# A change to a kernel

A Trainium2 kernel in Tile for eight cores. Each change is traced through the code before it is run; then its result is given, and at the end why.

## The inputs

From the reference program:

~~~python
D_MODEL = 1024
BATCH = 1
SEQ = 512
DEPTH = 1
N_META = 16
BLOCK_Q = 128
RMS_EPS = 1e-6
MLA_HEADS = 16
MLA_Q_RANK = 256
MLA_KV_RANK = 128
MLA_NOPE_DIM = 64
MLA_ROPE_DIM = 32
MLA_V_DIM = 64
MLA_WIDTH = MLA_HEADS * MLA_V_DIM
MLA_SCALE = 1.0 / math.sqrt(MLA_NOPE_DIM + MLA_ROPE_DIM)
ROPE_THETA = 10000.0
FOX_HEADS = 16
FOX_HEAD_DIM = 64
FOX_WIDTH = FOX_HEADS * FOX_HEAD_DIM
FOX_SCALE = 1.0 / math.sqrt(FOX_HEAD_DIM)
IN_SPLITS = (MLA_Q_RANK, MLA_KV_RANK, MLA_ROPE_DIM, MLA_WIDTH,
             FOX_WIDTH, FOX_WIDTH, FOX_WIDTH, FOX_HEADS, FOX_WIDTH,
             D_MODEL, D_MODEL)
IN_WIDTH = sum(IN_SPLITS)
kernel_name = 'hybrid_mla_fox_gated_merge'
_drawn_inputs = setup_float32
def setup_float32(seed: int = 0) -> dict:
    key = jax.random.key(0)
    ks = jax.random.split(key, 13)
    f32 = jnp.float32
    def gain(k, n):
        return 1.0 + 0.1 * jax.random.normal(k, (DEPTH, n), f32)
    def dense(k, fan_in, fan_out):
        return jax.random.normal(k, (DEPTH, fan_in, fan_out), f32) * fan_in ** -0.5
    return {
        'x': jax.random.normal(ks[0], (BATCH, SEQ, D_MODEL), f32),
        'meta_tokens': jax.random.normal(ks[1], (N_META, D_MODEL), f32),
        'pre_norm_g': gain(ks[2], D_MODEL),
        'w_in': dense(ks[3], D_MODEL, IN_WIDTH),
        'fox_forget_b': jax.random.uniform(ks[4], (DEPTH, FOX_HEADS), f32, 1.0, 4.0),
        'mla_q_norm_g': gain(ks[5], MLA_Q_RANK),
        'mla_kv_norm_g': gain(ks[6], MLA_KV_RANK),
        'w_uq': dense(ks[7], MLA_Q_RANK, MLA_HEADS * (MLA_NOPE_DIM + MLA_ROPE_DIM)),
        'w_ukv': dense(ks[8], MLA_KV_RANK, MLA_HEADS * (MLA_NOPE_DIM + MLA_V_DIM)),
        'w_br_mla': dense(ks[9], MLA_WIDTH, D_MODEL),
        'w_br_fox': dense(ks[10], FOX_WIDTH, D_MODEL),
        'w_out': dense(ks[11], D_MODEL, D_MODEL),
        'post_norm_g': gain(ks[12], D_MODEL),
    }
def setup_float32(seed=0):
    import zlib
    import numpy as np
    out = dict(_drawn_inputs(seed))
    spreads = {}
    factors = {}
    for name, (base, spread) in spreads.items():
        noise = np.random.default_rng([zlib.crc32(name.encode()), seed]).standard_normal(out[name].shape)
        drawn = base * np.exp(spread * noise) if base else spread * noise
        out[name] = __import__('jax').numpy.asarray(drawn.astype(out[name].dtype))
    for name, factor in factors.items():
        out[name] = (out[name] * factor).astype(out[name].dtype)
    return out
def setup_inputs():
    return {k: jnp.asarray(v).astype(jnp.bfloat16) for k, v in setup_float32(0).items()}
~~~

## The kernel

This version passes the check below. Parts that the changes do not touch are left out, as marked.

~~~python
import math
import ml_dtypes
import numpy as np
from concourse import bass, mybir
BF = mybir.dt.bfloat16
F32 = mybir.dt.float32
ACT = mybir.ActivationFunctionType
ALU = mybir.AluOpType
AX = mybir.AxisListType
D = 1024
NM = 16
S = 512
L = S + NM
EPS = 1e-6
MLA_SCALE = 1.0 / math.sqrt(96.0)
FOX_SCALE = 0.125
O_LAT, O_ZM, O_FQ, O_FK, O_FV, O_F, O_ZF, O_G = 0, 416, 1440, 2464, 3488, 4512, 4528, 5552
G8 = [list(range(8))]
# ... lines 19 to 26 left out
def _rope_tables():
    half = 16
    inv = 10000.0 ** (-np.arange(half, dtype=np.float64) / half)
    ang = np.arange(L, dtype=np.float64)[:, None] * inv[None, :]
    c, s = np.cos(ang), np.sin(ang)
    ktab = np.concatenate([c, c, -s, s], axis=1).astype(np.float32)
    cq = np.concatenate([c.T, c.T], 0)[:, NM:]
    sq = np.concatenate([-s.T, s.T], 0)[:, NM:]
    qtab = np.concatenate([cq, sq, cq, sq], 0).astype(ml_dtypes.bfloat16)
    return ktab, qtab
def kernel(tc, ins, outs):
    nc = tc.nc
    PE, DVE, SC, GP, SP = nc.tensor, nc.vector, nc.scalar, nc.gpsimd, nc.sync
    out = outs[0]
    x, meta, w_in = ins["x"], ins["meta_tokens"], ins["w_in"]
# ... lines 42 to 44 left out
    with tc.block(schedule_with_timeline_sim=True):
        with (
            tc.sbuf_pool(name="sb", bufs=1) as sb,
            tc.sbuf_pool(name="wk", bufs=2) as wk,
            tc.psum_pool(name="ps", bufs=2) as ps,
        ):
            def T(shape, dt, name):
                return sb.tile(shape, dt, name=name)
            def pbf(name, tag):
                return ps.tile([128, 1024], BF, name=name, tag=tag, bufs=2)
            def pf(name, tag):
                return ps.tile([128, 512], F32, name=name, tag=tag, bufs=2)
            def behind(ins, other):
                tc.add_manual_dep(ins.ins, other.ins.name,
                                  mybir.DependencyInfo(mybir.DependencyClass.NoSync, mybir.DependencyReason.DATA),
                                  reason="issue order")
            def after(ins, other):
                tc.add_manual_dep(ins.ins, other.ins.name,
# ... lines 63 to 66 left out
            for b in range(4):
                SP.dma_start(out=xb[b][:], in_=x[0, 128 * b:128 * (b + 1), :])
                if b == 1:
                    SP.dma_start(out=gl[0:8, :], in_=ins["pre_norm_g"][0, :].rearrange("(k p) -> k p", p=128))
# ... lines 71 to 78 left out
            SP.dma_start(out=gl[8:10, :], in_=ins["mla_q_norm_g"][0, :].rearrange("(k p) -> k p", p=128))
            SP.dma_start(out=gl[10:11, :], in_=ins["mla_kv_norm_g"][:, :])
            ktab = T([80, 64], F32, "ktab")
            SP.dma_start(out=ktab[64:80, :], in_=ktab_d[0:NM, :])
            SP.dma_start(out=ktab[0:64, :], in_=ktab_d[bass.ds(pid * 64 + NM, 64), :])
            fb = T([128, 2], BF, "fb")
            SP.dma_start(out=fb[:], in_=ins["fox_forget_b"][0:1, :].broadcast_to([128, 2]))
# ... lines 86 to 91 left out
            wfk, _ = wload("wfk", O_FK, 128)
            wfq, _ = wload("wfq", O_FQ, 128)
            wuq_r = T([128, 2, 192], BF, "wuq_r")
            SP.dma_start(out=wuq_r[:], in_=ins["w_uq"][0].rearrange("(k p) n -> p k n", p=128))
            wukv = T([128, 2, 128], BF, "wukv")
            for w in range(2):
                SP.dma_start(out=wukv[:, w, :].rearrange("p (h c) -> p h c", h=2),
                             in_=ins["w_ukv"][0].rearrange("p (h w c) -> p h w c", h=2, w=2)[:, :, w, :])
            qtab = T([128, S], BF, "qtab")
            SP.dma_start(out=qtab[:], in_=qtab_d[:, :])
            held = []
            wz = T([128, 8, 256], BF, "wz")
            held.append(SP.dma_start(out=wz[:, :, 128:256], in_=w_v[:, :, bass.ds(pid * 128 + O_ZF, 128)]))
            held.append(SP.dma_start(out=wz[:, :, 0:128], in_=w_v[:, :, bass.ds(pid * 128 + O_ZM, 128)]))
            wg, d = wload("wg", O_G, 256)
            held.append(d)
            wbr = {}
            for nm in ("w_br_mla", "w_br_fox", "w_out"):
                wbr[nm] = T([128, 8, D], BF, nm)
                v = ins[nm][0].rearrange("(k p) n -> p k n", p=128)
                for h in range(4):
                    held.append(SP.dma_start(out=wbr[nm][:, 2 * h:2 * h + 2, :], in_=v[:, 2 * h:2 * h + 2, :]))
            wout = wbr["w_out"]
            gbc = T([128, 512], BF, "gbc")
            xr = T([128, 512], BF, "xr")
            for h in range(2):
                held.append(SP.dma_start(out=gbc[64 * h:64 * h + 64, :],
                            in_=ins["post_norm_g"][0:1, 512 * h:512 * h + 512].broadcast_to([64, 512])))
# ... lines 120 to 123 left out
            SC.preload_act_table_set("natural_log_exp_and_others")
            ident = T([128, 128], BF, "ident")
            DVE.memset(ident[:], 1.0)
            GP.affine_select(out=ident[:], in_=ident[:], pattern=[[1, 128]], compare_op=ALU.is_equal, fill=0.0,
                             base=0, channel_multiplier=-1)
            W = T([128, 384], F32, "W")
            DVE.memset(W[:], 1.0)
            GP.affine_select(out=W[:], in_=W[:], pattern=[[1, 384]], compare_op=ALU.is_equal, fill=0.0,
                             base=-128, channel_multiplier=-1)
# ... lines 133 to 136 left out
            gp = pbf("gp", "mm")
            PE.transpose(gp[:, 0:8], gl[0:8, :], ident[0:8, 0:8])
            DVE.tensor_copy(out=gT[:, 0:8], in_=gp[:, 0:8])
            def power(name, src, n, c):
                t = T([128, c], F32, name + "l")
                SC.activation(out=t[0:n, :], in_=src, func=ACT.Ln)
                r = T([128, c], F32, name)
                SC.activation(out=r[0:n, :], in_=t[0:n, :], func=ACT.Exp, scale=-0.5)
                return r
            uT = T([128, 8, L], BF, "uT")
            uo = T([128, 8, 80], BF, "uo")
            for pr in range(2):
                for hf in range(2):
                    tp = pbf(f"tp{pr}{hf}", "w" if pr == 0 else "s")
                    for kk in range(4):
                        k = 4 * hf + kk
                        for b in range(2):
                            PE.transpose(tp[:, 256 * kk + 128 * b:256 * kk + 128 * b + 128],
                                         xb[2 * pr + b][:, 128 * k:128 * k + 128], ident[:])
                    c0 = NM + 256 * pr
                    for kk in range(4):
                        k = 4 * hf + kk
                        if kk < 2 or (kk == 2 and hf == 0):
                            lastD = DVE.tensor_scalar(out=uT[:, k, c0:c0 + 256], in0=tp[:, 256 * kk:256 * kk + 256],
                                              scalar1=gT[:, k:k + 1], scalar2=None, op0=ALU.mult)
                        else:
                            lastA = SC.activation(out=uT[:, k, c0:c0 + 256], in_=tp[:, 256 * kk:256 * kk + 256], func=ACT.Copy,
                                          scale=gT[:, k:k + 1])
            tp = pbf("tpo", "mm")
            for k in range(8):
                PE.transpose(tp[:, 80 * k:80 * k + 80], xo[0:80, 128 * k:128 * k + 128], ident[0:80, 0:80])
            lastD = DVE.tensor_tensor(out=uo[:], in0=tp[:, 0:640].rearrange("p (k t) -> p k t", k=8),
                              in1=gT[:, 0:8].unsqueeze(2).to_broadcast([128, 8, 80]), op=ALU.mult)
            GP.tensor_copy(out=uT[:, :, 0:NM], in_=uo[:, :, 64:80])
            sqa = T([128, D], BF, "sqa")
            sqd = T([128, D], BF, "sqd")
            for b, src, n in ((1, xb[0], 128), (2, xb[1], 128), (6, xo, 80), (3, xb[2], 128), (4, xb[3], 128)):
                if b in (1, 6, 3):
                    d = SC.activation(out=sqa[0:n, :], in_=src[0:n, :], func=ACT.Square, accum_out=ss[0:n, b:b + 1])
                    if b == 3:
                        behind(d, lastA)
                else:
                    d = DVE.scalar_tensor_tensor(out=sqd[0:n, :], in0=src[0:n, :], scalar=1.0, in1=src[0:n, :],
                                                 op0=ALU.mult, op1=ALU.mult, accum_out=ss[0:n, b:b + 1])
                    behind(d, lastD)
            mcol = T([128, 7], F32, "mcol")
            DVE.tensor_scalar(out=mcol[:], in0=ss[:], scalar1=1.0 / D, scalar2=EPS, op0=ALU.mult, op1=ALU.add)
# ... lines 184 to 186 left out
            rcol = r5[:, 1:5]
            mo = T([80, 2], F32, "mo")
            meps = T([80, 1], F32, "meps")
            DVE.tensor_scalar(out=meps[:], in0=mcol[0:80, 6:7], scalar1=EPS, scalar2=None, op0=ALU.mult)
            tri = T([128, L], BF, "tri")
            DVE.memset(tri[:].bitcast(F32), ONES2)
            GP.affine_select(out=tri[:], in_=tri[:], pattern=[[1, L]], compare_op=ALU.is_ge, fill=0.0,
                             base=0, channel_multiplier=-1)
            pair = T([128, 2, 64], F32, "pair")
            DVE.tensor_tensor(out=pair[:], in0=W[:, 128:192].unsqueeze(1).to_broadcast([128, 2, 64]),
                              in1=W[:, 192:256].unsqueeze(1).to_broadcast([128, 2, 64]), op=ALU.add)
            epst = T([128, 1], F32, "epst")
            DVE.memset(epst[:], EPS)
            KF = [T([128, L], BF, f"KF{h}") for h in range(2)]
            QF = [T([128, S], BF, f"QF{h}") for h in range(2)]
            KM = [T([128, L], BF, f"KM{h}") for h in range(2)]
            QM = [T([128, S], BF, f"QM{h}") for h in range(2)]
            VF = T([128, 5, 2, 65], BF, "VF")
            VM = T([128, 5, 2, 65], BF, "VM")
            LF = T([128, 5, 65], BF, "LF")
            PT = {(br, h): T([128, 6 * S], BF, f"P{br}{h}") for br in "fm" for h in range(2)}
            P = {k: t[:, 0:5 * S].rearrange("p (k c) -> p k c", k=5) for k, t in PT.items()}
            own0 = [(0, 64), (64, 128)]
            aug = [(64, 128), (0, 64)]
            for h in range(2):
                a, b = aug[h]
                DVE.memset(KF[h][a:b, :].bitcast(F32), ONES2)
                DVE.memset(QF[h][a:b, :], 0.0)
            DVE.memset(VF[:, :, :, 64:65], 2.0)
            DVE.memset(VM[:, :, :, 64:65], 2.0)
            DVE.memset(LF[:], 0.0)
            lat = pf("lat", "o")
            for k in range(8):
                PE.matmul(lat[0:80, 0:416], lhsT=uo[:, k, :], rhs=wlat[:, k, :], start=k == 0, stop=k == 7)
            lsq = wk.tile([128, 256], BF, name="lsq", tag="lsq", bufs=1)
            sq_ = T([80, 2], F32, "lss")
            SC.activation(out=lsq[0:80, :], in_=lat[0:80, 0:256], func=ACT.Square, accum_out=sq_[:, 0:1])
            SC.activation(out=lsq[0:80, 0:128], in_=lat[0:80, 256:384], func=ACT.Square, accum_out=sq_[:, 1:2])
            for j, n in ((0, 256), (1, 128)):
                DVE.scalar_tensor_tensor(out=mo[:, j:j + 1], in0=sq_[:, j:j + 1], scalar=1.0 / n, in1=meps[:],
                                         op0=ALU.mult, op1=ALU.add)
            ro = power("ro", mo[:], 80, 2)
            ln = T([80, 512], BF, "ln")
            DVE.tensor_scalar(out=ln[:, 0:256], in0=lat[0:80, 0:256], scalar1=ro[0:80, 0:1], scalar2=None, op0=ALU.mult)
            DVE.tensor_scalar(out=ln[:, 256:384], in0=lat[0:80, 256:384], scalar1=ro[0:80, 1:2], scalar2=None, op0=ALU.mult)
            kt1 = T([80, 32], F32, "kt1")
            kt2 = T([80, 32], F32, "kt2")
            DVE.scalar_tensor_tensor(out=kt1[:], in0=lat[0:80, 384:416], scalar=r5[0:80, 6:7], in1=ktab[:, 0:32], op0=ALU.mult,
                                     op1=ALU.mult)
            DVE.scalar_tensor_tensor(out=kt2[:, 0:16], in0=lat[0:80, 400:416], scalar=r5[0:80, 6:7], in1=ktab[:, 32:48], op0=ALU.mult,
                                     op1=ALU.mult)
            DVE.scalar_tensor_tensor(out=kt2[:, 16:32], in0=lat[0:80, 384:400], scalar=r5[0:80, 6:7], in1=ktab[:, 48:64], op0=ALU.mult,
                                     op1=ALU.mult)
            DVE.tensor_tensor(out=ln[:, 384:512].rearrange("p (r c) -> p r c", r=4),
                              in0=kt1[:].unsqueeze(1).to_broadcast([80, 4, 32]),
                              in1=kt2[:].unsqueeze(1).to_broadcast([80, 4, 32]), op=ALU.add)
            gp2 = pbf("gp2", "mm")
            PE.transpose(gp2[:, 0:11], gl[:], ident[0:11, 0:11])
            DVE.tensor_copy(out=gT[:, 8:11], in_=gp2[:, 8:11])
            tpl = pbf("tpl", "mm")
            for c in range(4):
                PE.transpose(tpl[:, 80 * c:80 * c + 80], ln[:, 128 * c:128 * c + 128], ident[0:80, 0:80])
            lat_tx = T([128, 4, 64], BF, "lat_tx")
            lat_m = T([128, 4, NM], BF, "lat_m")
            tv = tpl[:, 0:320].rearrange("p (c t) -> p c t", c=4)
            DVE.tensor_tensor(out=lat_tx[:, 0:3, :], in0=tv[:, 0:3, 0:64],
                              in1=gT[:, 8:11].unsqueeze(2).to_broadcast([128, 3, 64]), op=ALU.mult)
            lt = DVE.tensor_copy(out=lat_tx[:, 3, :], in_=tv[:, 3, 0:64])
            for d in held[0:3]:
                after(d, lt)
            DVE.tensor_tensor(out=lat_m[:, 0:3, :], in0=tv[:, 0:3, 64:80],
                              in1=gT[:, 8:11].unsqueeze(2).to_broadcast([128, 3, NM]), op=ALU.mult)
            DVE.tensor_copy(out=lat_m[:, 3, :], in_=tv[:, 3, 64:80])
            lat_rx = T([128, 8, 256], BF, "lat_rx")
            with tc.collective(replica_groups=G8, shared_outs=[lat_rx[:]], sems=1, stream="lat") as cc:
                (rs_,) = cc.sems
                inc = cc.remote_dma_broadcast_einops(lat_rx[:], lat_tx[:].rearrange("p c t -> p (c t)"), remote_sem=rs_,
                                                     repeat="R p f -> S p R f")
                cc.wait_inc(rs_, inc, acquire=[lat_rx[:]])
            lrx = lat_rx[:].rearrange("p r (c t) -> p r c t", c=4)
            R = T([128, L], F32, "R")
            rps0 = pf("rps0", "s")
            rps1 = pf("rps1", "o")
            for b in range(4):
                PE.matmul(rps0[:, 128 * b:128 * b + 128], lhsT=r5[:, b + 1:b + 2].to_broadcast([128, 128]), rhs=identf,
                          start=True, stop=True)
            PE.matmul(rps1[:, 0:NM], lhsT=r5[0:80, 6:7].to_broadcast([80, 128]), rhs=W[0:80, 192:208], start=True,
                      stop=True)
            PE.matmul(rps1[:, 64:69], lhsT=W[:, 112:240], rhs=r5[:, 1:6], start=True, stop=False)
            PE.matmul(rps1[:, 64:69], lhsT=W[:, 240:368], rhs=r5[:, 0:5], start=False, stop=False)
            PE.matmul(rps1[:, 64:65], lhsT=W[0:80, 192:320], rhs=r5[0:80, 6:7], start=False, stop=True)
            rp = T([128, 5], F32, "rp")
            DVE.tensor_copy(out=rp[:], in_=rps1[:, 64:69])
            DVE.tensor_copy(out=R[:, 0:NM], in_=rps1[:, 0:NM])
            SC.copy(out=R[:, NM:L], in_=rps0[:])
            rhalf = T([128, 4], F32, "rhalf")
            DVE.tensor_scalar(out=rhalf[:], in0=rcol[:], scalar1=0.5, scalar2=None, op0=ALU.mult)
            fl = T([128, 5, 2], F32, "fl")
            DVE.memset(fl[:, 4, :], 0.0)
            for g in range(2):
                vps = pf(f"vps{g}", "mm")
                kts = (0, 1, 2) if g == 0 else (3, 4)
                for j, kt in enumerate(kts):
                    n = 128 if kt < 4 else 16
                    for k in range(8):
                        PE.matmul(vps[0:n, 130 * j:130 * j + 130], lhsT=uT[:, k, 128 * kt:128 * kt + n], rhs=wfv[:, k, :],
                                  start=k == 0, stop=k == 7)
                for j, kt in enumerate(kts):
                    n = 128 if kt < 4 else 16
                    vv = vps[0:n, 130 * j:130 * j + 128].rearrange("p (h c) -> p h c", h=2)
                    DVE.scalar_tensor_tensor(out=fl[0:n, kt, :], in0=vps[0:n, 130 * j + 128:130 * j + 130],
                                             scalar=rp[0:n, kt:kt + 1], in1=fb[0:n, :], op0=ALU.mult, op1=ALU.add)
                    SC.activation(out=VF[0:n, kt, :, 0:64], in_=vv, func=ACT.Copy, scale=rp[0:n, kt:kt + 1])
            wuq = T([128, 2, 2, 128], BF, "wuq")
            for dst, src, h in (((0, 64), 0, 0), ((64, 96), 64, 0), ((96, 112), 80, 0), ((112, 128), 64, 0),
# ... lines 302 to 307 stand in the diff
            for h in range(2):
# ... lines 309 to 353 stand in the diff
            SC.activation(out=ab[:], in_=ab[:], func=ACT.Exp, scale=-1.0)
            SC.activation(out=ab[:], in_=ab[:], func=ACT.Ln, bias=1.0)
            lf = T([128, 10], F32, "lf")
            DVE.scalar_tensor_tensor(out=lf[:], in0=flf, scalar=0.0, in1=ab[:], op0=ALU.min, op1=ALU.subtract)
            lfv = lf[:].rearrange("p (a b) -> p a b", b=2)
            lh = T([128, 5, 4], BF, "lh")
            DVE.tensor_copy(out=lh[:, :, 0:2], in_=lfv)
# ... lines 361 to 366 stand in the diff
                n = 128 if kt < 4 else 16
# ... lines 368 to 482 stand in the diff
            u2 = T([128, 8, 64], F32, "u2")
            mT = T([128, 8, 64], BF, "mT")
            for br, w, off, u in (("m", wbr["w_br_mla"], 0, u1), ("f", wbr["w_br_fox"], 8, u2)):
                for hf in range(2):
                    yv = ybranch(br, w, hf)
                    a, b = 4 * hf, 4 * hf + 4
                    DVE.scalar_tensor_tensor(out=u[:, a:b, :], in0=grx[:, off + a:off + b, :], scalar=1.0, in1=yv,
                                             op0=ALU.add, op1=ALU.mult)
                    if br == "f":
                        DVE.tensor_tensor(out=mT[:, a:b, :], in0=u1[:, a:b, :], in1=u2[:, a:b, :], op=ALU.add)
# ... lines 493 to 499 stand in the diff
            SC.activation(out=sqx[:], in_=xp[:], func=ACT.Square, scale=0.5, accum_out=fss[:])
# ... lines 501 to 507 stand in the diff
            SC.activation(out=rr[:], in_=rl[:], func=ACT.Exp, scale=-0.5)
            ftx = T([128, 512], BF, "ftx")
            frx = [T([128, 8, 256], BF, f"frx{q}") for q in range(2)]
            for q in range(2):
                c = slice(256 * q, 256 * q + 256)
                DVE.scalar_tensor_tensor(out=ftx[:, c], in0=mg[:, c], scalar=rr[:], in1=xr[:, c], op0=ALU.mult,
                                         op1=ALU.add)
                with tc.collective(replica_groups=G8, shared_outs=[frx[q][:]], sems=1, stream=f"fin{q}") as cc:
                    (rs_,) = cc.sems
                    inc = cc.remote_dma_broadcast_einops(frx[q][:], ftx[:, c], remote_sem=rs_, repeat="R p f -> S p R f")
                    cc.wait_inc(rs_, inc, acquire=[frx[q][:]])
                for h in range(2):
                    c0 = 512 * h + 256 * q
                    SP.dma_start(out=out[0, :, c0:c0 + 256].rearrange("(r t) c -> t r c", t=64),
                                 in_=frx[q][64 * h:64 * h + 64, :, :])
~~~

## The check

Each version is built for the chip and then run in the instruction-level simulator with its race detector on. The run must end, and the outputs must be finite and agree with the reference within bounds. A version can fail by a data race, a semaphore race, a deadlock, NaN or inf, wrong values, a read of memory that it has not written, or a refusal by the build. The simulator fills memory that was never written with NaN and refuses most reads of bytes that still belong to an earlier tile. Tile gives a tile its slot at its first write; tiles of one tag take their slots in the order in which the code first writes them, while other ready work may be reordered; a deadlock over slots is found when the kernel is built.

## Change 1, to the kernel above

~~~diff
--- before.py
+++ after.py
@@ -302,6 +302,13 @@
                                 ((0, 32), 160, 1), ((32, 48), 176, 1), ((48, 64), 160, 1), ((64, 128), 96, 1)):
                 n = dst[1] - dst[0]
                 GP.tensor_copy(out=wuq[:, :, h, dst[0]:dst[1]], in_=wuq_r[:, :, src:src + n])
+            last = [None]
+            def chain(ins):
+                if last[0] is not None:
+                    behind(ins, last[0])
+                last[0] = ins
+            def M(*a, **k):
+                chain(PE.matmul(*a, **k))
             ckv = T([128, L], BF, "ckv")
             GP.tensor_copy(out=ckv[:, 0:NM], in_=lat_m[:, 2, :])
             DVE.tensor_copy(out=ckv[:, NM:L].rearrange("p (r t) -> p r t", r=8), in_=lrx[:, :, 2, :])
@@ -309,45 +316,6 @@
                 a, b = aug[h]
                 GP.tensor_copy(out=KM[h][a:b, 0:NM], in_=lat_m[a:b, 3, :])
                 GP.tensor_copy(out=KM[h][a:b, NM:L].rearrange("p (r t) -> p r t", r=8), in_=lrx[a:b, :, 3, :])
-            knp = pf("knp", "mm")
-            knm = pf("knm", "mm")
-            wk_n = wukv[:, 0, :]
-            PE.matmul(knp[:], lhsT=wk_n, rhs=ckv[:, NM:L], start=True, stop=True)
-            PE.matmul(knm[:, 0:NM], lhsT=wk_n, rhs=ckv[:, 0:NM], start=True, stop=True)
-            for h in range(2):
-                a, b = own0[h]
-                DVE.tensor_copy(out=KM[h][a:b, NM:L], in_=knp[a:b, :])
-                DVE.tensor_copy(out=KM[h][a:b, 0:NM], in_=knm[a:b, 0:NM])
-            for h in range(2):
-                qp = pf(f"qp{h}", "mm")
-                for c in range(2):
-                    PE.matmul(qp[:], lhsT=wuq[:, c, h, :], rhs=lrx[:, :, c, :], start=c == 0, stop=c == 1)
-                a, b = own0[h]
-                SC.copy(out=QM[h][a:b, :], in_=qp[a:b, :])
-                a, b = aug[h]
-                DVE.tensor_tensor(out=QM[h][a:b, :], in0=qp[a:b, :], in1=qtab[a:b, :], op=ALU.mult)
-            vmp = pf("vmp", "mm")
-            vmt = pf("vmt", "mm")
-            for kt in range(5):
-                n = 128 if kt < 4 else 16
-                dst = vmp[:, 128 * kt:128 * kt + 128] if kt < 4 else vmt[0:n, 0:128]
-                PE.matmul(dst, lhsT=ckv[:, 128 * kt:128 * kt + n], rhs=wukv[:, 1, :], start=True, stop=True)
-            DVE.tensor_copy(out=VM[:, 0:4, :, 0:64], in_=vmp[:].rearrange("p (k h c) -> p k h c", k=4, h=2))
-            DVE.tensor_copy(out=VM[0:16, 4, :, 0:64], in_=vmt[0:16, 0:128].rearrange("p (h c) -> p h c", h=2))
-            kps = pf("kps", "w")
-            kpm = pf("kpm", "s")
-            for k in range(8):
-                PE.matmul(kps[:], lhsT=wfk[:, k, :], rhs=uT[:, k, NM:L], start=k == 0, stop=k == 7)
-            for k in range(8):
-                PE.matmul(kpm[:, 0:NM], lhsT=wfk[:, k, :], rhs=uT[:, k, 0:NM], start=k == 0, stop=k == 7)
-            qps = pf("qps", "w")
-            for k in range(8):
-                PE.matmul(qps[:], lhsT=wfq[:, k, :], rhs=uT[:, k, NM:L], start=k == 0, stop=k == 7)
-            for h in range(2):
-                a, b = own0[h]
-                DVE.tensor_tensor(out=KF[h][a:b, NM:L], in0=kps[a:b, :], in1=R[a:b, NM:L], op=ALU.mult)
-                DVE.tensor_tensor(out=KF[h][a:b, 0:NM], in0=kpm[a:b, 0:NM], in1=R[a:b, 0:NM], op=ALU.mult)
-                DVE.tensor_tensor(out=QF[h][a:b, :], in0=qps[a:b, :], in1=R[a:b, NM:L], op=ALU.mult)
             flf = fl[:].rearrange("p a b -> p (a b)")
             ab = T([128, 10], F32, "ab")
             SC.activation(out=ab[:], in_=flf, func=ACT.Abs)
@@ -361,6 +329,146 @@
             DVE.tensor_tensor(out=lh[:, :, 2:4], in0=lfv, in1=lh[:, :, 0:2], op=ALU.subtract)
             DVE.tensor_copy(out=LF[:, :, 64:65], in_=lfv[:, :, 0:1])
             DVE.tensor_copy(out=LF[:, :, 0:1], in_=lfv[:, :, 1:2])
+            kps = pf("kps", "w")
+            small = pf("small", "s")
+            knp = pf("knp", "o")
+            for k in range(8):
+                M(kps[:], lhsT=wfk[:, k, :], rhs=uT[:, k, NM:L], start=k == 0, stop=k == 7)
+            for k in range(8):
+                M(small[:, 0:NM], lhsT=wfk[:, k, :], rhs=uT[:, k, 0:NM], start=k == 0, stop=k == 7)
+            wk_n = wukv[:, 0, :]
+            M(knp[:], lhsT=wk_n, rhs=ckv[:, NM:L], start=True, stop=True)
+            M(small[:, NM:2 * NM], lhsT=wk_n, rhs=ckv[:, 0:NM], start=True, stop=True)
+            for h in range(2):
+                a, b = own0[h]
+                SC.copy(out=KM[h][a:b, NM:L], in_=knp[a:b, :])
+                DVE.tensor_copy(out=KM[h][a:b, 0:NM], in_=small[a:b, NM:2 * NM])
+            for h in range(2):
+                qp = pf(f"qp{h}", "mm")
+                for c in range(2):
+                    M(qp[:], lhsT=wuq[:, c, h, :], rhs=lrx[:, :, c, :], start=c == 0, stop=c == 1)
+                a, b = own0[h]
+                SC.copy(out=QM[h][a:b, :], in_=qp[a:b, :])
+                a, b = aug[h]
+                DVE.tensor_tensor(out=QM[h][a:b, :], in0=qp[a:b, :], in1=qtab[a:b, :], op=ALU.mult)
+            vmp = pf("vmp", "o")
+            for kt in range(5):
+                n = 128 if kt < 4 else 16
+                dst = vmp[:, 128 * kt:128 * kt + 128] if kt < 4 else small[0:n, 128:256]
+                M(dst, lhsT=ckv[:, 128 * kt:128 * kt + n], rhs=wukv[:, 1, :], start=True, stop=True)
+            for h in range(2):
+                a, b = own0[h]
+                DVE.tensor_tensor(out=KF[h][a:b, NM:L], in0=kps[a:b, :], in1=R[a:b, NM:L], op=ALU.mult)
+                DVE.tensor_tensor(out=KF[h][a:b, 0:NM], in0=small[a:b, 0:NM], in1=R[a:b, 0:NM], op=ALU.mult)
+            DVE.tensor_copy(out=VM[:, 0:4, :, 0:64], in_=vmp[:].rearrange("p (k h c) -> p k h c", k=4, h=2))
+            DVE.tensor_copy(out=VM[0:16, 4, :, 0:64], in_=small[0:16, 128:256].rearrange("p (h c) -> p h c", h=2))
+            szt = T([128, 4, 256], F32, "szt")
+            sums = T([128, 4, 4], F32, "sums")
+            og = {br: T([128, 4, 128], BF, "og" + br) for br in "fm"}
+            otx = {br: T([128, S], BF, "otx" + br) for br in "fm"}
+            orx = {br: T([128, 8, 64], BF, "orx" + br) for br in "fm"}
+            ncum = T([128, 5, 2], F32, "ncum")
+            QK = {"f": (QF, KF, FOX_SCALE), "m": (QM, KM, MLA_SCALE)}
+            for t in PT.values():
+                GP.memset(t[:, S:S + 4 * 640].rearrange("p (k c) -> p k c", c=640)[:, :, 0:112], 0.0)
+            def score(br, h, kt):
+                p = P[(br, h)]
+                Q, K, scale = QK[br]
+                n = 128 if kt < 4 else 16
+                qs = max(0, 128 * kt - NM)
+                sp = pf(f"s{br}{h}{kt}", "s")
+                M(sp[0:n, 0:S - qs], lhsT=K[h][:, 128 * kt:128 * kt + n], rhs=Q[h][:, qs:S], start=True, stop=True)
+                bias = ncum[0:n, kt, h:h + 1] if br == "f" else 0.0
+                SC.activation(out=p[0:n, kt, qs:S], in_=sp[0:n, 0:S - qs], func=ACT.Exp, scale=scale, bias=bias)
+                w = 112 if kt == 0 else n
+                GP.affine_select(out=p[0:n, kt, qs:qs + w], in_=p[0:n, kt, qs:qs + w], pattern=[[1, w]],
+                                 compare_op=ALU.is_ge, fill=0.0, base=NM if kt == 0 else 0, channel_multiplier=-1)
+            ons = {}
+            def values(br, h):
+                p = P[(br, h)]
+                V, idx = (VF, h) if br == "f" else (VM, 2 + h)
+                op = pf(f"o{br}{h}", "o")
+                for qb in range(4):
+                    for kt in range(qb + 2):
+                        n = 128 if kt < 4 else 16
+                        M(op[:, 65 * qb:65 * qb + 65], lhsT=p[0:n, kt, 128 * qb:128 * qb + 128], rhs=V[0:n, kt, h, :],
+                          start=kt == 0, stop=kt == qb + 1)
+                ov = op[:, 0:260].rearrange("p (q c) -> p q c", c=65)
+                DVE.tensor_copy(out=sums[:, idx, :], in_=ov[:, :, 64])
+                rs = wk.tile([128, 4], F32, name=f"rs{br}{h}", tag="rs", bufs=2)
+                DVE.reciprocal(out=rs[:], in_=sums[:, idx, :])
+                DVE.tensor_tensor(out=rs[:], in0=rs[:], in1=rcol[:], op=ALU.mult)
+                on = ons[br, h] = wk.tile([128, 4, 64], F32, name=f"on{br}{h}", tag="on", bufs=3)
+                DVE.tensor_tensor(out=on[:], in0=ov[:, :, 0:64], in1=rs[:].unsqueeze(2).to_broadcast([128, 4, 64]),
+                                  op=ALU.mult)
+            def gate(br, h):
+                c = (128 if br == "f" else 0) + 64 * h
+                DVE.tensor_tensor(out=og[br][:, :, 64 * h:64 * h + 64], in0=ons[br, h][:], in1=szt[:, :, c:c + 64],
+                                  op=ALU.mult)
+            def ship(br):
+                tp = pbf("tpg" + br, "mm")
+                for qb in range(4):
+                    chain(PE.transpose(tp[:, 128 * qb:128 * qb + 128], og[br][:, qb, :], ident[:]))
+                DVE.tensor_copy(out=otx[br][:], in_=tp[:, 0:S])
+                with tc.collective(replica_groups=G8, shared_outs=[orx[br][:]], sems=1, stream="o" + br) as cc:
+                    (rs_,) = cc.sems
+                    inc = cc.remote_dma_broadcast_einops(orx[br][:], otx[br][:].rearrange("p (s t) -> p s t", s=8),
+                                                         remote_sem=rs_, rearrange="R p S t -> S p R t")
+                    cc.wait_inc(rs_, inc, acquire=[orx[br][:]])
+            gtx = T([128, 2, S], BF, "gtx")
+            grx = T([128, 16, 64], BF, "grx")
+            last_tanh = [None]
+            def filler():
+                for g in range(2):
+                    zp = pf(f"zp{g}", "w")
+                    th = wk.tile([128, 512], F32, name=f"th{g}", tag="th", bufs=2)
+                    for j in range(2):
+                        qb = 2 * g + j
+                        c = slice(256 * j, 256 * j + 256)
+                        for k in range(8):
+                            M(zp[:, c], lhsT=uT[:, k, NM + 128 * qb:NM + 128 * qb + 128], rhs=wz[:, k, :], start=k == 0,
+                              stop=k == 7)
+                            if k < 7:
+                                yield
+                        SC.activation(out=th[:, c], in_=zp[:, c], func=ACT.Tanh, scale=rhalf[:, qb:qb + 1])
+                        DVE.scalar_tensor_tensor(out=szt[:, qb, :], in0=th[:, c], scalar=1.0, in1=zp[:, c], op0=ALU.add,
+                                                 op1=ALU.mult)
+                        yield
+                for j in range(2):
+                    gps = pf(f"gps{j}", "w")
+                    for k in range(8):
+                        M(gps[:], lhsT=wg[:, k, 128 * j:128 * j + 128], rhs=uT[:, k, NM:L], start=k == 0, stop=k == 7)
+                        if k < 7:
+                            yield
+                    th = wk.tile([128, 512], F32, name=f"tg{j}", tag="th", bufs=2)
+                    DVE.tensor_tensor(out=th[:], in0=gps[:], in1=R[:, NM:L], op=ALU.mult)
+                    last_tanh[0] = SC.activation(out=gtx[:, j, :], in_=th[:], func=ACT.Tanh, scale=0.5)
+                    if j == 1:
+                        with tc.collective(replica_groups=G8, shared_outs=[grx[:]], sems=1, stream="g") as cc:
+                            (rs_,) = cc.sems
+                            inc = cc.remote_dma_broadcast_einops(grx[:].rearrange("p (r j) t -> p r j t", r=8),
+                                                                 gtx[:].rearrange("p j (s t) -> p j s t", s=8),
+                                                                 remote_sem=rs_, rearrange="R p j S t -> S p R j t")
+                            cc.wait_inc(rs_, inc, acquire=[grx[:]])
+                    yield
+            units = filler()
+            def fill(n):
+                for _ in range(n):
+                    next(units, None)
+            qps = pf("qps", "w")
+            def qmm(ks):
+                for k in ks:
+                    M(qps[:], lhsT=wfq[:, k, :], rhs=uT[:, k, NM:L], start=k == 0, stop=k == 7)
+            qmm((0, 1, 2))
+            score("m", 0, 0)
+            qmm((3, 4))
+            score("m", 0, 1)
+            qmm((5, 6))
+            score("m", 0, 2)
+            qmm((7,))
+            for h in range(2):
+                a, b = own0[h]
+                DVE.tensor_tensor(out=QF[h][a:b, :], in0=qps[a:b, :], in1=R[a:b, NM:L], op=ALU.mult)
             cps = pf("cps", "o")
             ones = tri[:, 400:528]
             for kt in range(5):
@@ -368,115 +476,71 @@
                 for t in range(kt + 1):
                     m = 128 if t < 4 else 16
                     lt = tri[0:m, 0:n] if t == kt else ones[0:m, 0:n]
-                    PE.matmul(cps[0:n, 4 * kt:4 * kt + 4], lhsT=lt, rhs=lh[0:m, t, :], start=t == 0, stop=t == kt)
-            ncum = T([128, 5, 2], F32, "ncum")
+                    M(cps[0:n, 4 * kt:4 * kt + 4], lhsT=lt, rhs=lh[0:m, t, :], start=t == 0, stop=t == kt)
+            score("m", 0, 3)
             ctmp = T([128, 5, 2], F32, "ctmp")
             for (p0, p1, a, b) in ((0, 128, 0, 4), (0, 16, 4, 5)):
                 cv = cps[p0:p1, 4 * a:4 * b].rearrange("p (k c) -> p k c", c=4)
                 DVE.tensor_copy(out=ctmp[p0:p1, a:b, :], in_=cv[:, :, 0:2])
-                DVE.scalar_tensor_tensor(out=ncum[p0:p1, a:b, :], in0=cv[:, :, 2:4], scalar=-1.0, in1=ctmp[p0:p1, a:b, :],
-                                         op0=ALU.mult, op1=ALU.subtract)
-            rps = pf("rps", "s")
+                DVE.scalar_tensor_tensor(out=ncum[p0:p1, a:b, :], in0=cv[:, :, 2:4], scalar=-1.0,
+                                         in1=ctmp[p0:p1, a:b, :], op0=ALU.mult, op1=ALU.subtract)
+            rps = pf("rps", "mm")
             for kt in range(5):
                 n = 128 if kt < 4 else 16
                 qs = max(0, 128 * kt - NM)
                 toff = NM if kt == 0 else 0
-                PE.matmul(rps[0:65, qs:S], lhsT=LF[0:n, kt, :], rhs=tri[0:n, toff:toff + S - qs], start=kt == 0,
-                          stop=kt == 4)
+                M(rps[0:65, qs:S], lhsT=LF[0:n, kt, :], rhs=tri[0:n, toff:toff + S - qs], start=kt == 0, stop=kt == 4)
+            score("m", 0, 4)
+            score("m", 1, 0)
             SC.activation(out=QF[0][64:65, :], in_=rps[64:65, :], func=ACT.Copy, scale=1.0 / FOX_SCALE)
             SC.activation(out=QF[1][0:1, :], in_=rps[0:1, :], func=ACT.Copy, scale=1.0 / FOX_SCALE)
-            szt = T([128, 4, 256], F32, "szt")
-            sums = T([128, 4, 4], F32, "sums")
-            og = {br: T([128, 4, 128], BF, "og" + br) for br in "fm"}
-            otx = {br: T([128, S], BF, "otx" + br) for br in "fm"}
-            orx = {br: T([128, 8, 64], BF, "orx" + br) for br in "fm"}
-            def scores(br, h, Q, K, scale):
-                p = P[(br, h)]
-                GP.memset(PT[(br, h)][:, S:S + 4 * 640].rearrange("p (k c) -> p k c", c=640)[:, :, 0:112], 0.0)
-                for kt in range(5):
-                    n = 128 if kt < 4 else 16
-                    qs = max(0, 128 * kt - NM)
-                    sp = pf(f"s{br}{h}{kt}", "s")
-                    PE.matmul(sp[0:n, 0:S - qs], lhsT=K[:, 128 * kt:128 * kt + n], rhs=Q[:, qs:S], start=True, stop=True)
-                    bias = ncum[0:n, kt, h:h + 1] if br == "f" else 0.0
-                    SC.activation(out=p[0:n, kt, qs:S], in_=sp[0:n, 0:S - qs], func=ACT.Exp, scale=scale, bias=bias)
-                    w = 112 if kt == 0 else n
-                    GP.affine_select(out=p[0:n, kt, qs:qs + w], in_=p[0:n, kt, qs:qs + w], pattern=[[1, w]],
-                                     compare_op=ALU.is_ge, fill=0.0, base=NM if kt == 0 else 0, channel_multiplier=-1)
-            def values(br, h, V, zoff, idx):
-                p = P[(br, h)]
-                op = pf(f"o{br}{h}", "o")
-                for qb in range(4):
-                    for kt in range(qb + 2):
-                        n = 128 if kt < 4 else 16
-                        PE.matmul(op[:, 65 * qb:65 * qb + 65], lhsT=p[0:n, kt, 128 * qb:128 * qb + 128],
-                                  rhs=V[0:n, kt, h, :], start=kt == 0, stop=kt == qb + 1)
-                ov = op[:, 0:260].rearrange("p (q c) -> p q c", c=65)
-                DVE.tensor_copy(out=sums[:, idx, :], in_=ov[:, :, 64])
-                rs = wk.tile([128, 4], F32, name=f"rs{br}{h}", tag="rs", bufs=2)
-                DVE.reciprocal(out=rs[:], in_=sums[:, idx, :])
-                DVE.tensor_tensor(out=rs[:], in0=rs[:], in1=rcol[:], op=ALU.mult)
-                on = wk.tile([128, 4, 64], F32, name=f"on{br}{h}", tag="on", bufs=2)
-                DVE.tensor_tensor(out=on[:], in0=ov[:, :, 0:64], in1=rs[:].unsqueeze(2).to_broadcast([128, 4, 64]),
-                                  op=ALU.mult)
-                DVE.tensor_tensor(out=og[br][:, :, 64 * h:64 * h + 64], in0=on[:],
-                                  in1=szt[:, :, zoff + 64 * h:zoff + 64 * h + 64], op=ALU.mult)
-            def ship(br):
-                tp = pbf("tpg" + br, "mm")
-                for qb in range(4):
-                    PE.transpose(tp[:, 128 * qb:128 * qb + 128], og[br][:, qb, :], ident[:])
-                DVE.tensor_copy(out=otx[br][:], in_=tp[:, 0:S])
-                with tc.collective(replica_groups=G8, shared_outs=[orx[br][:]], sems=1, stream="o" + br) as cc:
-                    (rs_,) = cc.sems
-                    inc = cc.remote_dma_broadcast_einops(orx[br][:], otx[br][:].rearrange("p (s t) -> p s t", s=8),
-                                                         remote_sem=rs_, rearrange="R p S t -> S p R t")
-                    cc.wait_inc(rs_, inc, acquire=[orx[br][:]])
-            scores("m", 0, QM[0], KM[0], MLA_SCALE)
-            scores("m", 1, QM[1], KM[1], MLA_SCALE)
-            scores("f", 0, QF[0], KF[0], FOX_SCALE)
-            scores("f", 1, QF[1], KF[1], FOX_SCALE)
-            for g in range(2):
-                zp = pf(f"zp{g}", "w")
-                for j in range(2):
-                    qb = 2 * g + j
-                    for k in range(8):
-                        PE.matmul(zp[:, 256 * j:256 * j + 256], lhsT=uT[:, k, NM + 128 * qb:NM + 128 * qb + 128],
-                                  rhs=wz[:, k, :], start=k == 0, stop=k == 7)
-                th = wk.tile([128, 512], F32, name=f"th{g}", tag="th", bufs=2)
-                for j in range(2):
-                    SC.activation(out=th[:, 256 * j:256 * j + 256], in_=zp[:, 256 * j:256 * j + 256], func=ACT.Tanh,
-                                  scale=rhalf[:, 2 * g + j:2 * g + j + 1])
-                DVE.scalar_tensor_tensor(out=szt[:, 2 * g:2 * g + 2, :].rearrange("p a b -> p (a b)"), in0=th[:], scalar=1.0,
-                                         in1=zp[:], op0=ALU.add, op1=ALU.mult)
-            values("m", 0, VM, 0, 2)
-            values("m", 1, VM, 0, 3)
+            fill(4)
+            score("m", 1, 1)
+            fill(4)
+            score("m", 1, 2)
+            fill(4)
+            score("m", 1, 3)
+            fill(2)
+            score("m", 1, 4)
+            fill(4)
+            score("f", 0, 0)
+            values("m", 0)
+            fill(2)
+            score("f", 0, 1)
+            fill(4)
+            score("f", 0, 2)
+            fill(4)
+            score("f", 0, 3)
+            values("m", 1)
+            score("f", 0, 4)
+            score("f", 1, 0)
+            fill(4)
+            gate("m", 0)
+            gate("m", 1)
+            score("f", 1, 1)
+            fill(3)
+            score("f", 1, 2)
+            fill(2)
+            score("f", 1, 3)
+            fill(1)
+            score("f", 1, 4)
+            values("f", 0)
+            gate("f", 0)
             ship("m")
-            values("f", 0, VF, 128, 0)
-            values("f", 1, VF, 128, 1)
+            fill(2)
+            values("f", 1)
+            gate("f", 1)
+            fill(5)
             ship("f")
-            gtx = T([128, 2, S], BF, "gtx")
-            grx = T([128, 16, 64], BF, "grx")
-            for j in range(2):
-                gps = pf(f"gps{j}", "w")
-                for k in range(8):
-                    PE.matmul(gps[:], lhsT=wg[:, k, 128 * j:128 * j + 128], rhs=uT[:, k, NM:L], start=k == 0, stop=k == 7)
-                th = wk.tile([128, 512], F32, name=f"tg{j}", tag="th", bufs=2)
-                DVE.tensor_tensor(out=th[:], in0=gps[:], in1=R[:, NM:L], op=ALU.mult)
-                last_tanh = SC.activation(out=gtx[:, j, :], in_=th[:], func=ACT.Tanh, scale=0.5)
-            with tc.collective(replica_groups=G8, shared_outs=[grx[:]], sems=1, stream="g") as cc:
-                (rs_,) = cc.sems
-                inc = cc.remote_dma_broadcast_einops(grx[:].rearrange("p (r j) t -> p r j t", r=8),
-                                                     gtx[:].rearrange("p j (s t) -> p j s t", s=8), remote_sem=rs_,
-                                                     rearrange="R p j S t -> S p R j t")
-                cc.wait_inc(rs_, inc, acquire=[grx[:]])
+            fill(64)
             pre = SC.preload_act_table_set("natural_log_exp_and_others")
-            behind(pre, last_tanh)
+            behind(pre, last_tanh[0])
             def ybranch(br, w, hf):
                 yp = pf(f"y{br}{hf}", "w")
                 for c in range(4):
                     ct = 4 * hf + c
                     for k in range(8):
-                        PE.matmul(yp[:, 64 * c:64 * c + 64], lhsT=w[:, k, 128 * ct:128 * ct + 128],
+                        M(yp[:, 64 * c:64 * c + 64], lhsT=w[:, k, 128 * ct:128 * ct + 128],
                                   rhs=orx[br][:, k, :], start=k == 0, stop=k == 7)
                 return yp[:, 0:256].rearrange("p (c t) -> p c t", c=4)
             u1 = T([128, 8, 64], F32, "u1")
@@ -493,7 +557,7 @@
             xp = pf("xp", "s")
             for k in range(8):
                 for h in range(2):
-                    PE.matmul(xp[64 * h:64 * h + 64, :], lhsT=mT[:, k, :], rhs=wout[:, k, 512 * h:512 * h + 512],
+                    M(xp[64 * h:64 * h + 64, :], lhsT=mT[:, k, :], rhs=wout[:, k, 512 * h:512 * h + 512],
                               start=k == 0, stop=k == 7)
             sqx = T([128, 512], BF, "sqx")
             fss = T([128, 1], F32, "fss")
@@ -501,7 +565,7 @@
             mg = T([128, 512], F32, "mg")
             DVE.scalar_tensor_tensor(out=mg[:], in0=xp[:], scalar=0.5, in1=gbc[:], op0=ALU.mult, op1=ALU.mult)
             fsp = pf("fsp", "o")
-            PE.matmul(fsp[:, 0:1], lhsT=pair[:].rearrange("p a b -> p (a b)"), rhs=fss[:], start=True, stop=True)
+            M(fsp[:, 0:1], lhsT=pair[:].rearrange("p a b -> p (a b)"), rhs=fss[:], start=True, stop=True)
             rl = T([128, 1], F32, "rl")
             SC.activation(out=rl[:], in_=fsp[:, 0:1], func=ACT.Ln, scale=1.0 / D, bias=epst[:])
             rr = T([128, 1], F32, "rr")
~~~

### Trace

1. Hunks in order. (a) Adds `chain` and `M`, a NoSync edge from each PE instruction to the previous one. (b) Removes the early kn, q, V and k blocks. (c) Re-adds them after the `lf`/`lh`/`LF` lines: `kps` on tag "w", `small` on "s" (replacing `kpm`, `knm`, `vmt`), `knp` and `vmp` on "o", `qp0`, `qp1` on "mm"; adds per-tile `score`, `values`, `gate`, `ship` and the generator `filler`; hoists the `PT` memsets; `on` goes to bufs=3. (d) `cps` and `rps` go through `M`, `rps` moves to "mm", and a hand-made interleaving with `fill(n)` replaces the serial calls. (e) `ybranch`, `xp` and `fsp` use `M`.

2. Do the new edges form a cycle? `behind(ins, last[0])` makes each PE instruction follow the one written just before it. Every edge points backwards in code order, as do the data edges. A cycle could still come from a slot whose release is written later than the tile that wants it. Each tag must be walked.

3. Tag "w", 2 slots: `tp00`, `tp01`, `kps`, `qps`, `zp0`, `zp1`, `gps0`, `gps1`, `ym0`, and so on. `zp0` needs `kps` free: its readers are the `KF[h][a:b, NM:L]` multiplies, written before the first `fill`. `zp1` needs `qps` free: the `QF` multiplies stand right after `qmm((7,))`. `gps0` needs both halves of `zp0` consumed, and the second half's readers come at the 16th `next`, while `gps0` starts at the 33rd. `ym0` follows `fill(64)`, and by then the readers of `gps0` have been emitted. No release is late.

4. Tag "s": `tp10`, `tp11`, `rps0`, `small`, then the scores. `sm00` takes the place of `rps0`, read by `SC.copy(out=R[:, NM:L]`, which is earlier. `sm01` needs `small` released; the last readers are `KF[h][a:b, 0:NM]` and `VM[0:16, 4, ...]`, both written before `units`. Each later score needs the Exp of the score two before it, emitted inside that call. `xp` comes last.

5. Tag "o": `lat`, `rps1`, `knp`, `vmp`, `cps`, `om0`, `om1`, `of0`, `of1`, `fsp`. `cps` waits for `knp`, read by the `SC.copy` into `KM`. `om0` waits for `vmp`, read by the `VM` copy. `om1` waits for `cps`, read by the `ctmp`/`ncum` pairs, all before `values("m", 0)`. Tag "mm": `gp`, `tpo`, `gp2`, `tpl`, `vps0`, `vps1`, `qp0`, `qp1`, `rps`, `tpgm`, `tpgf`. `rps` waits for `qp0`; `tpgm` waits for `qp1`; `tpgf` waits for `rps`, read by the two `QF` row activations. All are earlier, so the chain and the slots agree.

6. Are the filler counts right, so that `gate` does not read `szt` too soon? Per `qb`, k=0..6 yield seven times, and the eighth `next` issues k=7, the Tanh and the `szt` write. So `szt[:, qb]` is written at `next` 8, 16, 24 and 32. The fills before `gate("m", 0)` run 4, 8, 12, 14, 18, then 20, 24, 28 and finally 32. Exactly 32: the fourth write has been emitted when the gate is written. One fewer would have read unwritten bytes; the count lands on the boundary and is sufficient.

7. The rest: 35, 37, 38, then 40 after `ship("m")` (`gps0` finished), 45 before `ship("f")`, and `fill(64)` runs to 48. `last_tanh[0]` is set before `behind(pre, last_tanh[0])`, and the "g" collective is emitted before `grx` is read. No `yield` lies inside its `with`.

8. Could groups sharing a bank corrupt one another? In `small`, the k group on columns 0:16 stops before the kn matmul starts on 16:32, and kt=4 of V writes 128:256 later. The Trainium skill's PSUM page says a starting matmul clears written-bits over the bank but leaves data alone, so finished columns survive. In `zp0` the half 0:256 ends with `stop=k == 7` before the half 256:512 starts. The open `zp` and `qps` groups are interrupted only by matmuls in other banks: scores in "s", values in "o".

9. PE now writes `zp[:, 256:512]` while ACT and DVE may read `zp[:, 0:256]`, and DVE reads `small` between PE writes. The PSUM page makes a simultaneous access to one bank and quadrant an error. Tile serializes same-bank accesses of two engines within one tensor, so the j=1 matmul waits for the Tanh and the `szt` operation. Those depend only on j=0 matmuls, hence no loop. The collision suspicion is answered.

10. First reads of the scores. `score("m", 0, 0)` reads `KM[0]` (own rows from `knp` and `small`, other rows from the GP copies) and `QM[0]` (both halves from `qp0`), all written above. `score("f", 0, 0)` needs `ncum`, `QF[0]` row 64 and `KF`; `ncum` and the row activations precede it. `ncum[0:16, 4]` is written by the (0, 16, 4, 5) pass. The `PT` memsets precede every score.

11. `values` reads: m0 follows `score("m", 0, 4)`; m1 follows `score("m", 1, 4)`; f0 follows `score("f", 0, 4)`; f1 follows `score("f", 1, 4)`. For qb=3 the k-tiles are 0 to 4, with n=16 at the last, matching the 16 rows written. The zero strips stay: kt=2 gets columns 128 to 240, exactly the part below qs=240 that qb=1 reads.

12. `on`, bufs=3: `onm0`, `onm1`, `onf0` fill three slots; `onf1` reuses that of `onm0`, whose `gate("m", 0)` is earlier. `rs` is consumed inside its own call. `th`: `tg0` needs `th0` free, read at `next` 8 and 16. Growth is 1 KiB per partition.

13. Operands. The `szt` operation has one PSUM input, `zp`, and one SBUF input, `th`, at 256 columns each. `KM` copies by ACT read PSUM and write SBUF rows 64:128 or 0:64. GP touches only SBUF. All shapes match, and the 130-column and 65-column groups remain inside one bank.

14. Activation tables: Exp and Tanh now alternate. The ScalarE page says a load is placed before each activation needing another set, and that one set holds both exp and tanh. The later preload of the log set stands behind the last Tanh. Cost only.

15. Loads of `wz` and `wg` are tracked writes. Parts of the delayed-load handling are left out, but the printed `after(d, lt)` binds them to `lt`, which precedes the lat collective and waits for nothing in the chain.

16. Weighing: no fault was met. The riskiest new access is the `szt` read in `gate("m", 0)`, closed by the `fill(4)` just before it, which reaches the 32nd unit. Slot order across the PE chain is second, closed in steps 3 to 5. The forecast is that this version passes.

Verdict before the run: it passes the check (chance of passing: 85 in 100).

### Result

The version passed the check.

## Why change 1 passed

A near version read memory that it had not written, or went out of bounds:

~~~text
concourse.bass_interp.WorkerFailure: Worker process crashed during simulation: 1 (exit code 1), 2 (exit code 1), 3 (exit code 1), 4 (exit code 1), 5 (exit code 1), 6 (exit code 1), 7 (exit code 1), 8 (exit code 1)
Worker 1 raised RuntimeError: Attempt to read data for sbuf tensor szt_487 (id: 78) accessed memory that's partially uninitialized
(The other workers' errors are in this exception's `raised`, and on stderr.)
~~~

From that version to this one:

~~~diff
--- before.py
+++ after.py
@@ -384,7 +384,8 @@
                 GP.affine_select(out=p[0:n, kt, qs:qs + w], in_=p[0:n, kt, qs:qs + w], pattern=[[1, w]],
                                  compare_op=ALU.is_ge, fill=0.0, base=NM if kt == 0 else 0, channel_multiplier=-1)
+            ons = {}
             def values(br, h):
                 p = P[(br, h)]
-                V, zoff, idx = (VF, 128, h) if br == "f" else (VM, 0, 2 + h)
+                V, idx = (VF, h) if br == "f" else (VM, 2 + h)
                 op = pf(f"o{br}{h}", "o")
                 for qb in range(4):
@@ -398,9 +399,11 @@
                 DVE.reciprocal(out=rs[:], in_=sums[:, idx, :])
                 DVE.tensor_tensor(out=rs[:], in0=rs[:], in1=rcol[:], op=ALU.mult)
-                on = wk.tile([128, 4, 64], F32, name=f"on{br}{h}", tag="on", bufs=2)
+                on = ons[br, h] = wk.tile([128, 4, 64], F32, name=f"on{br}{h}", tag="on", bufs=3)
                 DVE.tensor_tensor(out=on[:], in0=ov[:, :, 0:64], in1=rs[:].unsqueeze(2).to_broadcast([128, 4, 64]),
                                   op=ALU.mult)
-                DVE.tensor_tensor(out=og[br][:, :, 64 * h:64 * h + 64], in0=on[:],
-                                  in1=szt[:, :, zoff + 64 * h:zoff + 64 * h + 64], op=ALU.mult)
+            def gate(br, h):
+                c = (128 if br == "f" else 0) + 64 * h
+                DVE.tensor_tensor(out=og[br][:, :, 64 * h:64 * h + 64], in0=ons[br, h][:], in1=szt[:, :, c:c + 64],
+                                  op=ALU.mult)
             def ship(br):
                 tp = pbf("tpg" + br, "mm")
@@ -513,4 +516,6 @@
             score("f", 1, 0)
             fill(4)
+            gate("m", 0)
+            gate("m", 1)
             score("f", 1, 1)
             fill(3)
@@ -521,7 +526,9 @@
             score("f", 1, 4)
             values("f", 0)
+            gate("f", 0)
             ship("m")
             fill(2)
             values("f", 1)
+            gate("f", 1)
             fill(5)
             ship("f")
~~~

The easiest break was the read of `szt` when its producer is spread over a generator. `filler` finishes one `szt[:, qb, :]` on every eighth `next`: seven yields at k=0 to 6, then k=7, the Tanh and the write. All four slices therefore exist, in written order, after 32 units. `gate("m", 0)` reads all four.

In this version the `fill` calls before it sum to 4+4+4+2+4+2+4+4+4 = 32, and the last `fill(4)` stands directly above `gate("m", 0)`.

In the near version the multiply by `szt[:, :, zoff + 64 * h:zoff + 64 * h + 64]` stood inside `values`. `values("m", 0)` comes after 18 units, when only qb 0 and 1 had been written; `values("m", 1)` comes after 28, with three. That fits the message on `szt_487`, "partially uninitialized". The message does not name the reading instruction; the multiply in `values("m", 0)` is the likely one.

The rule, from the code and the message: a read written ahead of its writer gets no dependence on it. `ons` lets `values` finish without `szt`, while `gate` is written after the count is reached. The third `on` slot is not part of the repair: both gates of "m" stand before `values("f", 0)`, so by the code two slots would be enough.

The trace in hindsight. The forecast was right, and step 6 decided it: its running sum and the writes at 8, 16, 24 and 32 recount exactly, and the near version's message bears out its remark that too few units read unwritten bytes. Step 12 supports it: `onf1` takes the slot of `onm0`, gated earlier.

Step 8 left out the `gps0` group, open at 38 units while `ship("m")` transposes into "mm", and the `gps1` group, open at 45 units while `ship("f")` does the same; each time it is again another bank. Step 15 leaned on the left-out body of `after`. The run settles slot order, first reads and the build for the simulator. Behaviour on a chip: not run.

To carry over. When a producer is turned into a generator advanced by hand-placed `fill` calls, add up the units before each consumer and compare the sum with the unit that writes the last slice it reads.
